# A change to a kernel

A Trainium2 kernel in raw Bass. Each change is traced through the code before it is run; then its result is given, and at the end why.

## The inputs

From the reference program:

~~~python
D_MODEL = 1024
BATCH = 1
SEQ = 256
DEPTH = 2
CTX_LEN = 256
GRID_W = 64
N_EVEN = (DEPTH + 1) // 2
N_ODD = DEPTH // 2
EPS = 1e-6
LRU_WIDTH = D_MODEL
LRU_BLOCKS = 16
LRU_BLOCK = LRU_WIDTH // LRU_BLOCKS
LRU_C = 8.0
CONV_WIDTH = 4
CONV_LEFT = 2
DN_HEADS = 8
DN_DK = 128
DN_DV = 128
DN_CHUNK = 64
DN_QKV = DN_HEADS * (2 * DN_DK + DN_DV)
GATE_COL_SCALE = 0.1
EVEN_SPLITS = [LRU_WIDTH, 2 * LRU_WIDTH, 2 * LRU_WIDTH + DN_QKV, 2 * LRU_WIDTH + DN_QKV + DN_HEADS * DN_DV,
               2 * LRU_WIDTH + DN_QKV + DN_HEADS * DN_DV + 2 * DN_HEADS]
EVEN_IN_COLS = 2 * LRU_WIDTH + DN_QKV + DN_HEADS * DN_DV + 4 * DN_HEADS
EVEN_MIX = LRU_WIDTH + DN_HEADS * DN_DV
N_Q_HEADS = 8
N_KV_HEADS = 4
Q_PER_KV = N_Q_HEADS // N_KV_HEADS
HEAD_DIM = 128
ROPE_AXIS_DIM = HEAD_DIM // 2
ROPE_THETA = 10000.0
Q_BLOCK = 128
ATT_COLS = (N_Q_HEADS + 2 * N_KV_HEADS) * HEAD_DIM
D_FF = 4 * D_MODEL
kernel_name = 'hybrid_rglru_gdn_gqa_prefix_dit'
F32 = jnp.float32
~~~

The reference program's inputs, by name, type and shape:

~~~text
x: float32 [1, 256, 1024]
c: float32 [1, 1024]
ctx: float32 [1, 256, 1024]
c_ctx: float32 [1024]
norm_mix_g: float32 [2, 1024]
norm_mlp_g: float32 [2, 1024]
w_mod: float32 [2, 1024, 6144]
b_mod: float32 [2, 6144]
mlp_w1: float32 [2, 1024, 4096]
mlp_w2: float32 [2, 4096, 1024]
even_w_in: float32 [1, 1024, 6176]
lru_conv_w: float32 [1, 4, 1024]
lru_conv_b: float32 [1, 1024]
lru_w_a: float32 [1, 2, 16, 64, 64]
lru_b_a: float32 [1, 2, 1024]
lru_w_i: float32 [1, 2, 16, 64, 64]
lru_b_i: float32 [1, 2, 1024]
lru_lambda: float32 [1, 2, 1024]
dn_conv_w: float32 [1, 4, 3072]
dn_a_log: float32 [1, 2, 8]
dn_dt_bias: float32 [1, 2, 8]
dn_norm_g: float32 [1, 128]
even_w_out: float32 [1, 2048, 1024]
attn_w_qkv: float32 [1, 1024, 2048]
attn_q_norm_g: float32 [1, 128]
attn_k_norm_g: float32 [1, 128]
attn_w_o: float32 [1, 1024, 1024]
final_norm_g: float32 [1024]
~~~

## The kernel

This version passes the check below. Parts that the changes do not touch are left out, as marked.

~~~python
from contextlib import ExitStack
import numpy as np
import concourse.bass as bass
from concourse import mybir
F32 = mybir.dt.float32
F32R = mybir.dt.float32r
ACT = mybir.ActivationFunctionType
ALU = mybir.AluOpType
ENG = mybir.EngineType
P = 128
D = 1024
KT = D // P
T = 512
CTX = 256
NT = T // P
# ... lines 16 to 22 left out
MOD_BATCH, MOD_ALL = 8, 48
PRIME_SPLIT, PRIME_EVAC, PRIME_SLOT, PRIME_MOD, PRIME_HID = 4, 4, 2, 4, 4
CONST_AT = {}
def make_consts():
# ... lines 27 to 36 left out
    half = P // 4
# ... lines 38 to 72 left out
        for half in (0, 1):
# ... lines 74 to 89 left out
def build(nc, a, out):
    ctx = ExitStack()
    with ctx:
# ... lines 93 to 114 left out
        beta = place("beta", [NT, 16])
        gate_raw = place("gate_raw", [NT, 32])
        g_log = place("g_log", [NT, 16])
        neg_eg = place("neg_eg", [NT, 16])
        e_rest = place("e_rest", [NT, 16])
# ... lines 120 to 132 left out
        qkv = F("qkv", 0, [24, T])
# ... lines 134 to 155 left out
        d_n = F("d_n", 80, [2, 4, P])
        d_t = F("d_t", 84, [2, 4, P])
        d_tt = F("d_tt", 88, [2, 4, P])
        d_at = F("d_at", 92, [2, 4, P])
        d_gu = F("d_gu", 96, [2, 4, P])
        d_vd = F("d_vd", 96, [2, 4, P])
        d_dt = F("d_dt", 100, [2, 4, P])
        d_vn = F("d_vn", 100, [2, 4, P])
        d_eg = F("d_eg", 104, [2, 4, P])
        d_qd = F("d_qd", 108, [2, 4, P])
        d_s = F("d_s", 112, [2, 4, P])
        d_r = F("d_r", 116, [2, 4, P])
        d_pc = F("d_pc", 120, [2, 4, P // 2])
# ... lines 169 to 171 left out
        k_tok = at("k_tok", mod_off + 8192, [2, 4, P])
        v_tok = at("v_tok", mod_off + 8192 + 4096, [2, 4, P])
# ... lines 174 to 191 left out
        bank = [ctx.enter_context(nc.psum_tensor(f"bank{i}", [P, 512], F32)) for i in range(8)]
        MODB, X0, X1, X2 = 4, 5, 6, 7
        def C(name):
            lo_, hi_ = CONST_AT[name]
            return cst[:, lo_:hi_]
# ... lines 197 to 238 left out
        l2 = {x: sem(f"l2_{x}") for x in ("sq", "ss", "rs", "out")}
# ... lines 240 to 243 left out
        p_tok, a_tok = sem("p_tok"), sem("a_tok")
        v_gu = sem("v_gu")
        p_dt, a_dt = sem("p_dt"), sem("a_dt")
        p_kk = sem("p_kk")
        v_n = sem("v_n")
        v_tt = sem("v_tt")
        p_x1, a_t1 = sem("p_x1"), sem("a_t1")
        v_at = sem("v_at")
        p_ks = sem("p_ks")
        v_r = sem("v_r")
        p_p, v_pc = sem("p_p"), sem("v_pc")
        p_tp, v_t = sem("p_tp"), sem("v_t")
        p_x, a_tt = sem("p_x"), sem("a_tt")
        p_vn, v_vn, v_vd = sem("p_vn"), sem("v_vn"), sem("v_vd")
        p_o, a_o, v_o = sem("p_o"), sem("a_o"), sem("v_o")
        p_s, v_s = sem("p_s"), sem("v_s")
        v_s0 = sem("v_s0")
# ... lines 261 to 263 left out
        p_pt, a_pt, p_pv, a_ah, v_al = sem("p_pt"), sem("a_pt"), sem("p_pv"), sem("a_ah"), sem("v_al")
        v_y, p_y, a_y, s_out = sem("v_y"), sem("p_y"), sem("a_y"), sem("s_out")
        norm_sems = {}
        for n in ("mix0", "mlp0", "mix1", "mlp1", "fin"):
            norm_sems[n] = {x: sem(f"{n}_{x}") for x in ("sq", "ss", "rt", "t", "hi", "lo")}
# ... lines 269 to 279 stand in the diff
                return v_.rearrange("p a (b two s) -> p (a b) two s", two=2, s=s_)[:, :, g]
            return v_.rearrange("p (b two s) -> p b two s", two=2, s=s_)[:, :, g]
        block = ctx.enter_context(nc.Block())
        w_dram = {"w_in": a["even_w_in"][0], "w_out": a["even_w_out"][0], "w_qkv": a["attn_w_qkv"][0], "w_o": a["attn_w_o"][0],
                  "w1_0": a["mlp_w1"][0], "w1_1": a["mlp_w1"][1], "w2_0": a["mlp_w2"][0], "w2_1": a["mlp_w2"][1]}
        @block.sync
        def _(sp):
            def rows(dst, r0, src, n):
                sp.dma_start(dst[r0:r0 + n, :], src).then_inc(s_in, 16)
# ... lines 289 to 323 left out
            for s in ORDER:
# ... lines 325 to 331 left out
                if s["name"] == "up00":
                    sp.wait_ge(mod_t, MOD_ALL // MOD_BATCH)
# ... lines 334 to 342 left out
                if s["name"] == "out":
# ... lines 344 to 347 left out
                    sp.wait_ge(mod_used, 2 * MOD_ALL + PRIME_MOD)
# ... lines 349 to 357 left out
        def _(pool):
# ... lines 359 to 361 left out
        def _(act):
# ... lines 363 to 368 left out
            def mod_copy(b):
                act.wait_ge(mod_used, 2 * MOD_BATCH * (b + 1) + PRIME_MOD)
                act.activation(mod_row[:, :], bank[MODB][:, :], ACT.Copy).then_inc(mod_rows, 1)
# ... lines 372 to 444 left out
            def norm(sems_, layer, which, c0, before=None):
                n = T - c0
                segs = [x for x in SEGS if x[1] >= c0]
                for k in range(KT):
                    if before:
                        act.wait_ge(evac_done, 2 * SEG[before]["pair"] + k + 1 + PRIME_EVAC)
                    act.activation(n_sq[:, k, 0:n], xT[:, k, c0:T], ACT.Square).then_inc(sems_["sq"], 1)
                act.preload_act_table_set("natural_log_exp_and_others")
                act.wait_ge(sems_["ss"], KT)
                alink(act.activation(n_rt[:, 0:n], bank[X0][:, 0:n], ACT.Ln, scale=1.0 / D, bias=C("eps")))
                act.activation(n_rs[:, 0:n], n_rt[:, 0:n], ACT.Exp, scale=-0.5).then_inc(sems_["rt"], 1)
# ... lines 456 to 461 left out
                for k in range(KT):
                    act.wait_ge(sems_["t"], k + 1)
                    for v, t0, t1 in segs:
                        sh = modv[:, layer, 3 * which, k, v:v + 1]
                        act.activation(h_hi[:, k, t0:t1], n_t[:, k % 4, t0 - c0:t1 - c0], ACT.Identity, bias=sh)\
                           .then_inc(sems_["hi"], 1)
# ... lines 468 to 470 left out
            for k in range(0, KT, 2):
                act.wait_ge(s_xps, k + 1)
                act.activation(xT[:, k], bank[X1][:, :], ACT.Copy).then_inc(s_xa, 1)
# ... lines 474 to 477 left out
            act.activation(wg_hi[:, :, :], wg[:, :, :], ACT.Copy).then_inc(s_gate, 1)
# ... lines 479 to 482 left out
            act.activation(gate_raw[:, :, :], gp, ACT.Copy).then_inc(s_gate, 1)
# ... lines 484 to 488 left out
            act.activation(gate_bias[:, 1, :], gate_bias[:, 1, :], ACT.Exp).then_inc(s_gate, 1)
# ... lines 490 to 492 left out
            act.activation(e_rest[:, :, :], bank[X1][:, 64:128].rearrange("p (n c) -> p n c", c=16), ACT.Exp).then_inc(s_gate, 1)
            for b in range(4):
# ... lines 495 to 506 left out
                for d in range(2):
                    for tt in range(2):
# ... lines 509 to 512 left out
                        act.activation(l_a[:, j], l_a[:, j], ACT.Exp, scale=cc).then_inc(l_exp, 1)
                act.wait_ge(l_w, b + 1)
                act.activation(l_t[:, :, :], l_t[:, :, :], ACT.Sqrt, scale=-1.0).then_inc(l_sqrt, 1)
            def rstd(sems_, tiles, scale):
                act.preload_act_table_set("natural_log_exp_and_others")
                for i in range(len(tiles) + 1):
                    if i < len(tiles):
                        if i >= 2:
                            act.wait_ge(sems_["ss"], i - 1)
                        x_, n = tiles[i]
                        act.activation(sq2[:, i % 2, 0:n], x_, ACT.Square).then_inc(sems_["sq"], 1)
                    if i >= 1:
                        j = i - 1
                        n = tiles[j][1]
                        act.wait_ge(sems_["ss"], j + 1)
                        if j >= 2:
                            act.wait_ge(sems_["out"], j - 1)
                        alink(act.activation(rt2[:, j % 2, 0:n], bank[(X0, X1)[j % 2]][:, 0:n], ACT.Ln, scale=scale, bias=C("eps")))
                        act.activation(rs2[:, j % 2, 0:n], rt2[:, j % 2, 0:n], ACT.Exp, scale=-0.5).then_inc(sems_["rs"], 1)
# ... lines 532 to 570 stand in the diff
            for t_ in range(16):
                if t_ == 8:
                    rstd(dnn, [(qkv[:, 16 + h], T) for h in range(8)], 1.0 / P)
                if t_ >= 8:
                    act.wait_ge(dnn["out"], t_ - 8 + 1)
                act.activation(mix_hi[:, t_], xc[:, t_] if t_ < 8 else qkv[:, 8 + t_], ACT.Copy).then_inc(s_mix_hi, 1)
            segment(SEG["out"])
            def mlp(layer, last):
                nm = f"mlp{layer}"
                norm(norm_sems[nm], layer, 1, 0 if layer == 0 else CTX, ("out", "wo")[layer])
                for half in (0, 1):
                    segment(SEG[f"up{layer}{half}"])
# ... lines 583 to 589 left out
            for h in range(4):
                act.wait_ge(p_v1, h + 1)
                act.activation(v1_tok[:, h].rearrange("p a c -> p (a c)"), bank[(X2, 3)[h % 2]][:, :], ACT.Copy).then_inc(a_v1, 1)
            def heads_out(h):
                act.wait_ge(p_pv, 2 * h + 2)
                act.activation(att_hi[:, h, CTX:T], bank[(X0, X1)[h % 2]][:, 0:T - CTX], ACT.Copy).then_inc(a_ah, 1)
            for i in range(17):
# ... lines 597 to 602 left out
                if i >= 1:
# ... lines 604 to 607 left out
                    act.activation(probT[:, j % 2].rearrange("p a c -> p (a c)"), bank[2 + j % 2][:, :], ACT.Copy).then_inc(a_pt, 1)
# ... lines 609 to 614 left out
            for i in range(4):
                act.wait_ge(p_y, i + 1)
                act.activation(o_tok[:, i // 2, (i % 2) * 512:(i % 2) * 512 + 512], bank[i][:, :], ACT.Copy).then_inc(a_y, 1)
        @block.vector
        def _(dve):
            dve.sem_inc(split_done, PRIME_SPLIT)
            dve.sem_inc(evac_done, PRIME_EVAC)
            dve.sem_inc(hid_done, PRIME_HID)
            def link(ins):
                dcount[0] += 1
                ins.then_inc(link_d, 1)
                dve.wait_ge(link_d, dcount[0])
            def split_lo(u, j):
                dve.wait_ge(hi_ready, u + 1)
                dve.tensor_tensor(w_lo[:, j % SPLIT], raw[:, j % RAW], w_hi[:, j % SPLIT].bitcast(F32),
                                  ALU.subtract).then_inc(split_done, 1)
# ... lines 631 to 634 left out
            def segment(s, last=False):
                per_body = 2 * s["upp"]
                name = s["name"]
                def evac(it, pair):
                    ps_done = it * per_body + (s["unit"] + (pair + 1) * s["upp"] + PRIME_SLOT)
                    if name in ("xr", "qkv"):
                        buf, cn, nt_, base_, cb = (xc, "conv_w", 8, 0, 0) if name == "xr" else (qkv, "dn_conv", 24, 8, 24)
                        cb = 2 * s["pair"]
                        for n, (j, o0, i0, w_) in enumerate(((1, 1, 0, 255), (0, 2, 0, 254), (3, 0, 1, 255))):
                            for t in range(2):
# ... lines 645 to 651 left out
                                ins = dve.scalar_tensor_tensor(
# ... lines 653 to 672 left out
                    else:
# ... lines 674 to 676 left out
                        for t in range(2):
                            tl = it * 4 + (2 * pair + t)
                            for v, t0, t1 in SEGS:
# ... lines 680 to 682 left out
                                ins = dve.scalar_tensor_tensor(
# ... lines 684 to 703 left out
            def evac_mod(b):
                dve.wait_ge(mod_t, b + 1)
                for half in range(2):
                    t_ = 16 * b + 8 * half
                    ps = bank[MODB][:, 256 * half:256 * half + 256].rearrange("p (i g w) -> p g i w", i=2, g=4)[:, :, :, 0:2]
                    b_ = V("b_mod", t_, 8).rearrange("p (g i) -> p g i", i=2).unsqueeze(3).to_broadcast([P, 4, 2, 2])
                    o_ = modv[:, :, :, :, :].rearrange("p l a k v -> p (l a k) v")[:, t_:t_ + 8]
                    link(dve.tensor_tensor(o_.rearrange("p (g i) v -> p g i v", i=2), ps, b_, ALU.add))
                dve.sem_inc(s_mod, 1)
# ... lines 713 to 716 left out
            def norm(sems_, layer, which, c0):
                n = T - c0
                segs = [x for x in SEGS if x[1] >= c0]
                dve.wait_ge(sems_["rt"], 1)
                if which is None:
                    return
                def scaled(k):
                    if k >= 4:
                        dve.wait_ge(sems_["lo"], k - 3)
                    for i, (v, t0, t1) in enumerate(segs):
                        ins = dve.scalar_tensor_tensor(out=n_t[:, k % 4, t0 - c0:t1 - c0], in0=xT[:, k, t0:t1],
                                                       scalar=gain[:, layer, which, k, v:v + 1],
                                                       in1=n_rs[:, t0 - c0:t1 - c0], op0=ALU.mult, op1=ALU.mult)
                    ins.then_inc(sems_["t"], 1)
                def low(k):
                    dve.wait_ge(sems_["hi"], len(segs) * (k + 1))
                    for v, t0, t1 in segs:
                        ins = dve.scalar_tensor_tensor(out=h_lo[:, k, t0:t1], in0=n_t[:, k % 4, t0 - c0:t1 - c0],
                                                       scalar=modv[:, layer, 3 * which, k, v:v + 1],
                                                       in1=h_hi[:, k, t0:t1].bitcast(F32), op0=ALU.add, op1=ALU.subtract)
                    ins.then_inc(sems_["lo"], 1)
# ... lines 738 to 746 left out
            dve.tensor_copy(vec[:, VEC_C:VEC_C + 96], bank[X0][:, 2 * P:2 * P + 96]).then_inc(s_vec, 1)
            for k in range(1, KT, 2):
                dve.wait_ge(s_xps, k + 1)
                dve.tensor_copy(xT[:, k], bank[X2][:, :]).then_inc(s_xd, 1)
# ... lines 751 to 757 left out
            dve.tensor_tensor(wg_lo[:, :, :], wg[:, :, :], wg_hi[:, :, :].bitcast(F32), ALU.subtract).then_inc(s_gate, 1)
# ... lines 759 to 770 left out
            link(dve.tensor_tensor(sp_a[:, :], sp_a[:, :], sp_b[:, :], ALU.mult))
            link(dve.tensor_tensor(sp_b[:, :], sp_a[:, :], sp_a[:, :], ALU.mult))
            link(dve.tensor_scalar(sp_p[:, :], sp_b[:, :], 1.0 / 17, None, ALU.mult))
            for n in range(15, 1, -2):
                link(dve.scalar_tensor_tensor(out=sp_p[:, :], in0=sp_p[:, :], scalar=1.0 / n, in1=sp_b[:, :], op0=ALU.add,
                                              op1=ALU.mult))
            link(dve.scalar_tensor_tensor(out=sp_p[:, :], in0=sp_p[:, :], scalar=1.0, in1=sp_a[:, :], op0=ALU.add, op1=ALU.mult))
            link(dve.tensor_scalar(sp_x[:, :], sp_x[:, :], 0.0, None, ALU.max))
            link(dve.scalar_tensor_tensor(out=sp_x[:, :], in0=sp_p[:, :], scalar=2.0, in1=sp_x[:, :], op0=ALU.mult, op1=ALU.add))
            link(dve.scalar_tensor_tensor(out=g_log[:, :, :], in0=sp_x[:, 0:64].rearrange("p (n c) -> p n c", c=16), scalar=-1.0,
                                          in1=gate_bias[:, 1, :].unsqueeze(1).to_broadcast([P, NT, 16]), op0=ALU.mult,
                                          op1=ALU.mult))
# ... lines 783 to 788 stand in the diff
                                         op1=ALU.mult).then_inc(l_w, 1)
                for d in range(2):
                    ins = dve.tensor_tensor(l_i[:, 2 * d:2 * d + 2], l_i[:, 2 * d:2 * d + 2], xc[:, 2 * b:2 * b + 2], ALU.mult)
                link(ins)
                dve.wait_ge(l_sqrt, b + 1)
                link(dve.tensor_tensor(l_i[:, :, :], l_i[:, :, :], l_t[:, :, :], ALU.mult))
                for tt in range(2):
                    dve.tensor_tensor_scan(l_q[:, tt], l_a[:, tt], l_i[:, tt], 0.0, ALU.mult, ALU.add)
                    j = 2 + tt
                    ins = dve.tensor_tensor_scan(l_q[:, j, CTX - 1::-1], l_a[:, j, CTX - 1::-1], l_i[:, j, CTX - 1::-1],
                                                 0.0, ALU.mult, ALU.add)
                link(ins)
                for tt in range(2):
                    j = 2 + tt
                    ins = dve.tensor_tensor_scan(l_q[:, j, T - 1:CTX - 1:-1], l_a[:, j, T - 1:CTX - 1:-1],
                                                 l_i[:, j, T - 1:CTX - 1:-1], l_q[:, j, 0:1], ALU.mult, ALU.add)
# ... lines 805 to 902 stand in the diff
            make_gain(1, 1)
            for t_ in range(8):
                dve.wait_ge(s_mix_hi, t_ + 1)
                dve.tensor_tensor(mix_lo[:, t_], xc[:, t_], mix_hi[:, t_].bitcast(F32), ALU.subtract).then_inc(s_mix_lo, 1)
            for h in range(8):
                dve.wait_ge(dnn["rs"], h + 1)
                y_ = qkv[:, 16 + h]
                link(dve.scalar_tensor_tensor(out=y_, in0=y_, scalar=V("dn_g"), in1=rs2[:, h % 2], op0=ALU.mult, op1=ALU.mult))
                dve.tensor_tensor(y_, y_, siluz[:, h], ALU.mult).then_inc(dnn["out"], 1)
            for h in range(8):
                dve.wait_ge(s_mix_hi, 9 + h)
                dve.tensor_tensor(mix_lo[:, 8 + h], qkv[:, 16 + h], mix_hi[:, 8 + h].bitcast(F32), ALU.subtract)\
# ... lines 915 to 925 left out
            for i in range(12):
                dve.wait_ge(qkn["rs"], i + 1)
                y_, n, gn = (q1[:, i], T - CTX, "q_g") if i < 8 else (k1[:, i - 8], T, "k_g")
# ... lines 929 to 931 left out
            for i in range(6):
                b_ = i % 2
                y_ = q1[:, 2 * i:2 * i + 2, :] if i < 4 else k1[:, 2 * i - 8:2 * i - 6, CTX:T]
# ... lines 935 to 938 left out
                dve.tensor_tensor(y_, rope_a[:, b_], rope_b[:, b_], ALU.add).then_inc(v_rope, 1)
            def head_low(h):
                dve.wait_ge(a_ah, h + 1)
                dve.tensor_tensor(att_lo[:, h, CTX:T], bank[(X0, X1)[h % 2]][:, 0:T - CTX], att_hi[:, h, CTX:T].bitcast(F32),
                                  ALU.subtract).then_inc(v_al, 1)
# ... lines 944 to 962 left out
        def _(pe):
            pe.sem_inc(slot_free, PRIME_SLOT)
            pe.sem_inc(mod_used, PRIME_MOD)
# ... lines 966 to 973 left out
            def mod_flip(b):
                pe.wait_ge(mod_rows, b + 1)
                for i in range(4):
                    mm = pe.transpose(bank[MODB][:, i * P:(i + 1) * P], mod_row[:, i * P:(i + 1) * P], C("ident"))
                mm.then_inc(mod_t, 1)
            mod_next = [0]
            def mod_filler(n):
                for _ in range(n):
                    m = mod_next[0]
                    b, c = m // (2 * MOD_BATCH), m // 2 % MOD_BATCH
                    if b and m % (2 * MOD_BATCH) == 0:
                        pe.wait_ge(s_mod, b)
                    mod_unit(m, m % RAW, c % 4, c // 4 * UNIT_C)
                    mod_next[0] += 1
            def segment(s, hi, lo, n0, ready=None):
                per_body = 2 * s["upp"]
# ... lines 990 to 1011 left out
            def sumsq(sems_, n):
                for k in range(KT):
                    pe.wait_ge(sems_["sq"], k + 1)
                    pe.matmul(bank[X0][:, 0:n], C("ones"), n_sq[:, k, 0:n], start=(k == 0), stop=(k == KT - 1))\
                      .then_inc(sems_["ss"], 1)
# ... lines 1017 to 1019 left out
            pe.transpose(bank[X0][:, 2 * P:2 * P + 96], rowsC[0:96, :], C("ident")[0:96, 0:96]).then_inc(s_rows, 1)
# ... lines 1021 to 1053 left out
            for t_ in range(8):
                if t_ >= 1:
                    pe.wait_ge(l_sig, 4 * t_)
                for d in range(2):
                    for g in range(2):
                        mm = pe.matmul(bank[2 * d + g][:, :], lru_w[:, 2 * d + g, t_], xc[:, t_], start=True, stop=True)
                mm.then_inc(s_lps, 1)
# ... lines 1061 to 1176 stand in the diff
            segment(SEG["out"], mix_hi, mix_lo, 0)
            def mlp(layer, last):
                nm, n0 = f"mlp{layer}", 0 if layer == 0 else CTX
                sumsq(norm_sems[nm], T - n0)
                for half in (0, 1):
                    s_ = SEG[f"up{layer}{half}"]
                    segment(s_, h_hi, h_lo, n0, normed(nm) if half == 0 else None)
                    segment(SEG[f"down{layer}{half}"], hid_hi, hid_lo, n0,
# ... lines 1185 to 1199 left out
            for i in range(6):
                if i >= 2:
                    pe.wait_ge(v_rope, i - 1)
                y_ = q1[:, 2 * i:2 * i + 2, :] if i < 4 else k1[:, 2 * i - 8:2 * i - 6, CTX:T]
                pe.matmul(bank[i % 2][:, :], C("rot"), y_, start=True, stop=True).then_inc(p_rot, 1)
            pe.wait_ge(v_rope, 6)
            pe.wait_ge(a_v1, 4)
            def scores(i):
                if i >= 2:
                    pe.wait_ge(a_ex, i - 1)
                h, qt = i // 2, i % 2
                pe.matmul(bank[i % 2][:, :], q1[:, h, qt * P:(qt + 1) * P], k1[:, h // 2], start=True, stop=True).then_inc(p_sc, 1)
# ... lines 1212 to 1261 left out
~~~

## The check

Each version is built for the chip and then run in the instruction-level simulator with its race detector on. The run must end, and the outputs must be finite and agree with the reference within bounds. A version can fail by a data race, a semaphore race, a deadlock, NaN or inf, wrong values, a read of memory that it has not written, or a refusal by the build. The simulator fills memory that was never written with NaN and refuses most reads of bytes that still belong to an earlier tile.

## Change 1, to the kernel above

~~~diff
--- before.py
+++ after.py
@@ -269,11 +269,17 @@
         dcount = [0]
         acount = [0]
         STEPS = [(hg, st, (st, (1, 0, 3, 2)[st])) for hg in range(2) for st in range(4)]
-        MOD_TURN = {2: 3, 5: 4}
+        HALVES = 2 * len(STEPS)
+        MOD_TURN = 8
         LEVELS = (2, 4, 8, 16, 32, 64)
         BA, BB, BC = (0, 2), (1, 3), (X0, X1)
-        def lev(ss, l, g):
-            return (ss * len(LEVELS) + l) * 2 + g + 1
+        def half(q):
+            hg, st, chunk = STEPS[q // 2]
+            return q % 2, 4 * hg, st, chunk[q % 2]
+        def lev(q, l):
+            return q * len(LEVELS) + l + 1
+        def out_count(q):
+            return 2 * (q // 4) + q % 2 + 1
         def half_cols(buf, g, a_, s_):
             v_ = buf[:, g, a_] if a_ is not None else buf[:, g]
             if a_ is None:
@@ -532,39 +538,50 @@
             act.wait_ge(l_out, 8)
             act.wait_ge(evac_done, 2 * SEG["out"]["pair"] + PRIME_EVAC)
             act.wait_ge(s_silu, 24)
+            mod_copy(2)
             rstd(l2, [(qkv[:, t_], T) for t_ in range(16)], 1.0)
-            mod_copy(2)
-            for ss, (hg, st, chunk) in enumerate(STEPS):
-                if ss in MOD_TURN:
-                    mod_copy(MOD_TURN[ss])
-                seg_ = st // 2
-                if st % 2 == 0:
-                    for i in range(4):
-                        n = i // 2
-                        act.wait_ge(p_tok, (ss // 2) * 4 + i + 1)
-                        dst = (k_tok, v_tok)[i % 2][:, n].rearrange("p a c -> p (a c)")
-                        act.activation(dst, bank[(X2, X0)[i % 2]][:, :], ACT.Copy).then_inc(a_tok, 1)
-                for g in range(2):
-                    q_ = 2 * ss + g
-                    act.wait_ge(p_dt, q_ + 1)
-                    if ss >= 1:
-                        act.wait_ge(v_s, q_ - 1)
-                    act.activation(d_dt[:, g].rearrange("p a c -> p (a c)"), bank[BA[g]][:, :], ACT.Exp)
-                    act.activation(d_eg[:, g].rearrange("p a c -> p (a c)"), bank[BB[g]][:, :], ACT.Exp).then_inc(a_dt, 1)
-                for g in range(2):
-                    q_ = 2 * ss + g
-                    act.wait_ge(p_x1, q_ + 1)
-                    act.activation(d_t[:, g].rearrange("p a c -> p (a c)"), bank[BB[g]][:, :], ACT.Copy).then_inc(a_t1, 1)
+            mod_copy(3)
+            def flat(ap):
+                return ap.rearrange("p a c -> p (a c)")
+            def tokens(i):
+                act.wait_ge(p_tok, i + 1)
+                act.activation(flat((v_tok, k_tok)[i % 4 // 2][:, i % 2]), bank[X2][:, :], ACT.Copy).then_inc(a_tok, 1)
+            def decays(q):
+                g = q % 2
+                act.wait_ge(p_dt, q + 1)
+                if q >= 2:
+                    act.wait_ge(v_s, q - 1)
+                act.activation(flat(d_dt[:, g]), bank[BA[g]][:, :], ACT.Exp)
+                act.activation(flat(d_eg[:, g]), bank[BB[g]][:, :], ACT.Exp).then_inc(a_dt, 1)
+            def pairs(q):
+                act.wait_ge(p_x1, q + 1)
+                act.activation(flat(d_t[:, q % 2]), bank[BB[q % 2]][:, :], ACT.Copy).then_inc(a_t1, 1)
+            tokens(0)
+            tokens(1)
+            decays(0)
+            pairs(0)
+            for q in range(HALVES + 1):
+                this, tail, prep = q < HALVES, q >= 1, q + 1 < HALVES
+                if q == MOD_TURN:
+                    mod_copy(4)
                 for l in range(len(LEVELS)):
-                    for g in range(2):
-                        act.wait_ge(p_x, lev(ss, l, g))
-                        act.activation(d_tt[:, g].rearrange("p a c -> p (a c)"), bank[BB[g]][:, :], ACT.Copy).then_inc(a_tt, 1)
-                if st % 2 == 0:
-                    for g in range(2):
-                        act.wait_ge(p_o, 2 * ss + g + 1)
-                        n = chunk[g]
-                        act.activation(qkv[:, 16 + 4 * hg:20 + 4 * hg, n * P:(n + 1) * P],
-                                       bank[BB[g]][:, :].rearrange("p (a c) -> p a c", a=4), ACT.Copy).then_inc(a_o, 1)
+                    if this and l in (2, 4) and q % 4 == 0:
+                        tokens(q + 1 + l // 2)
+                    if prep and l in (2, 4) and q % 4 == 3:
+                        tokens(q + l // 2)
+                    if this:
+                        act.wait_ge(p_x, lev(q, l))
+                        act.activation(flat(d_tt[:, q % 2]), bank[BB[q % 2]][:, :], ACT.Copy).then_inc(a_tt, 1)
+                    if l == 1 and tail:
+                        g, h0, st, n = half(q - 1)
+                        if st % 2 == 0:
+                            act.wait_ge(p_o, q)
+                            act.activation(qkv[:, 16 + h0:20 + h0, n * P:(n + 1) * P],
+                                           bank[BB[g]][:, :].rearrange("p (a c) -> p a c", a=4), ACT.Copy).then_inc(a_o, 1)
+                    if l == 2 and prep:
+                        decays(q + 1)
+                    if l == 4 and prep:
+                        pairs(q + 1)
             mod_copy(5)
             act.wait_ge(v_o, 8)
             act.wait_ge(v_s, 16)
@@ -783,6 +800,8 @@
             dve.tensor_scalar(lru_c, lru_c, -LRU_C, None, ALU.mult).then_inc(s_gate, 1)
             segment(SEG["yr"])
             for b in range(4):
+                if b == 3:
+                    evac_mod(1)
                 dve.wait_ge(l_exp, 4 * (b + 1))
                 link(dve.tensor_tensor(l_q[:, :, :], l_a[:, :, :], l_a[:, :, :], ALU.mult))
                 dve.scalar_tensor_tensor(out=l_t[:, :, :], in0=l_q[:, :, :], scalar=1.0, in1=l_t[:, :, :], op0=ALU.add,
@@ -805,98 +824,126 @@
                 link(ins)
                 link(dve.tensor_tensor(l_q[:, 0:2], l_q[:, 0:2], l_q[:, 2:4], ALU.add))
                 dve.tensor_tensor(xc[:, 2 * b:2 * b + 2], l_q[:, 0:2], gy[:, 2 * b:2 * b + 2], ALU.mult).then_inc(l_out, 2)
-                if b == 2:
-                    evac_mod(1)
             dve.wait_ge(s_gate, 7)
             link(dve.tensor_scalar(neg_eg[:, :, :], neg_eg[:, :, :], -1.0, None, ALU.mult))
+            evac_mod(2)
             for t_ in range(16):
                 dve.wait_ge(l2["rs"], t_ + 1)
                 dve.scalar_tensor_tensor(out=qkv[:, t_], in0=qkv[:, t_], scalar=float(P) ** -0.5 if t_ < 8 else 1.0,
                                          in1=rs2[:, t_ % 2], op0=ALU.mult, op1=ALU.mult).then_inc(l2["out"], 1)
-            evac_mod(2)
-            for ss, (hg, st, chunk) in enumerate(STEPS):
-                heads = slice(4 * hg, 4 * hg + 4)
-                def cols(buf, g):
-                    n = chunk[g]
-                    return buf[:, n, 8 * g + 4 * hg:8 * g + 4 * hg + 4].unsqueeze(2).to_broadcast([P, 4, P])
-                def mask(name, w_=P):
-                    return C(name).unsqueeze(1).to_broadcast([P, 4, w_])
-                def flat(ap):
-                    return ap.rearrange("p a c -> p (a c)")
-                def ps4(b_, c0_=0, w_=P):
-                    return bank[b_][:, c0_:c0_ + 4 * w_].rearrange("p (a c) -> p a c", a=4)
+            evac_mod(3)
+            def cols(buf, q):
+                g, h0, st, n = half(q)
+                return buf[:, n, 8 * g + h0:8 * g + h0 + 4].unsqueeze(2).to_broadcast([P, 4, P])
+            def mask(name, w_=P):
+                return C(name).unsqueeze(1).to_broadcast([P, 4, w_])
+            def ps4(b_, c0_=0, w_=P):
+                return bank[b_][:, c0_:c0_ + 4 * w_].rearrange("p (a c) -> p a c", a=4)
+            def log_gates(q):
+                g, h0, st, n = half(q)
                 if st == 0:
-                    if ss:
-                        dve.wait_ge(p_s, 2 * ss)
-                    link(dve.memset(d_s[:, :, :, :], 0.0))
-                    if ss == 0:
-                        dve.wait_ge(l2["out"], 16)
-                        dve.sem_inc(v_s0, 1)
-                for g in range(2):
-                    if ss:
-                        dve.wait_ge(p_s, 2 * ss - 1 + g)
-                    dve.tensor_tensor(d_gu[:, g], mask(("le", "ge")[g]), cols(g_log, g), ALU.mult).then_inc(v_gu, 1)
-                for g in range(2):
-                    q_ = 2 * ss + g
-                    dve.wait_ge(a_dt, q_ + 1)
-                    dve.wait_ge(p_kk, 2 * q_ + 1)
-                    for a_ in range(4):
-                        ins = dve.scalar_tensor_tensor(out=d_n[:, g, a_], in0=bank[BC[g]][:, a_ * P:(a_ + 1) * P],
-                                                       scalar=beta[:, chunk[g], 8 * g + 4 * hg + a_:8 * g + 4 * hg + a_ + 1],
-                                                       in1=d_dt[:, g, a_], op0=ALU.mult, op1=ALU.mult)
-                    ins.then_inc(v_n, 1)
-                    dve.wait_ge(v_n, q_ + 1)
-                    link(dve.tensor_tensor(d_r[:, g], d_n[:, g], mask(("pair_f", "pair_r")[g]), ALU.mult))
-                    dve.tensor_tensor(d_tt[:, g], mask("ident"), d_r[:, g], ALU.subtract).then_inc(v_tt, 1)
-                for g in range(2):
-                    q_ = 2 * ss + g
-                    n = chunk[g]
-                    dve.wait_ge(p_kk, 2 * q_ + 2)
-                    link(dve.tensor_tensor(d_at[:, g], ps4(BA[g]), d_dt[:, g], ALU.mult))
-                    dve.tensor_tensor(d_qd[:, g], qkv[:, heads, n * P:(n + 1) * P], d_eg[:, g], ALU.mult)
-                    dve.tensor_tensor(d_at[:, g], d_at[:, g], mask(("le", "ge")[g]), ALU.mult).then_inc(v_at, 1)
+                    link(dve.memset(d_s[:, g], 0.0))
+                if q >= 2:
+                    dve.wait_ge(p_s, q - 1)
+                dve.tensor_tensor(d_gu[:, g], mask(("le", "ge")[g]), cols(g_log, q), ALU.mult).then_inc(v_gu, 1)
+            def system(q):
+                g, h0, st, n = half(q)
+                dve.wait_ge(a_dt, q + 1)
+                dve.wait_ge(p_kk, 2 * q + 1)
+                for a_ in range(4):
+                    c_ = 8 * g + h0 + a_
+                    ins = dve.scalar_tensor_tensor(out=d_n[:, g, a_], in0=bank[BC[g]][:, a_ * P:(a_ + 1) * P],
+                                                   scalar=beta[:, n, c_:c_ + 1], in1=d_dt[:, g, a_], op0=ALU.mult, op1=ALU.mult)
+                ins.then_inc(v_n, 1)
+            def pairs(q):
+                g = q % 2
+                dve.wait_ge(v_n, q + 1)
+                link(dve.tensor_tensor(d_r[:, g], d_n[:, g], mask(("pair_f", "pair_r")[g]), ALU.mult))
+                dve.tensor_tensor(d_tt[:, g], mask("ident"), d_r[:, g], ALU.subtract).then_inc(v_tt, 1)
+            def scores(q):
+                dve.wait_ge(p_kk, 2 * q + 2)
+                link(dve.tensor_tensor(d_at[:, q % 2], ps4(BA[q % 2]), d_dt[:, q % 2], ALU.mult))
+            def decayed_q(q):
+                g, h0, st, n = half(q)
+                dve.tensor_tensor(d_qd[:, g], qkv[:, h0:h0 + 4, n * P:(n + 1) * P], d_eg[:, g], ALU.mult)
+            def masked_scores(q):
+                g = q % 2
+                dve.tensor_tensor(d_at[:, g], d_at[:, g], mask(("le", "ge")[g]), ALU.mult).then_inc(v_at, 1)
+            def rest_of_v(q):
+                g, h0, st, n = half(q)
+                dve.wait_ge(p_ks, q + 1)
+                dve.wait_ge(a_tok, q // 4 * 4 + 2)
+                for a_ in range(4):
+                    c_ = 8 * g + h0 + a_
+                    ins = dve.scalar_tensor_tensor(out=d_r[:, g, a_], in0=bank[BC[g]][:, a_ * P:(a_ + 1) * P],
+                                                   scalar=neg_eg[:, n, c_:c_ + 1], in1=v_tok[:, n % 2, a_],
+                                                   op0=ALU.mult, op1=ALU.add)
+                ins.then_inc(v_r, 1)
+            def values(q):
+                g = q % 2
+                dve.wait_ge(p_vn, q + 1)
+                dve.tensor_tensor(d_vn[:, g], ps4(BA[g]), cols(beta, q), ALU.mult).then_inc(v_vn, 1)
+                dve.wait_ge(v_vn, q + 1)
+                dve.tensor_tensor(d_vd[:, g], d_vn[:, g], cols(e_rest, q), ALU.mult).then_inc(v_vd, 1)
+            def add_output(q):
+                g, h0, st, n = half(q)
+                dve.wait_ge(p_o, q + 1)
+                dve.wait_ge(a_o, 2 * (q // 4) + 2)
+                y_ = qkv[:, 16 + h0:20 + h0, n * P:(n + 1) * P]
+                dve.tensor_tensor(y_, y_, ps4(BB[g]), ALU.add).then_inc(v_o, 1)
+            def state(q):
+                g = q % 2
+                dve.wait_ge(p_s, q + 1)
+                last_col = (P - 1, 0)[g]
+                for a_ in range(4):
+                    ins = dve.scalar_tensor_tensor(out=d_s[:, g, a_], in0=d_s[:, g, a_],
+                                                   scalar=d_eg[:, g, a_, last_col:last_col + 1],
+                                                   in1=bank[BC[g]][:, a_ * P:(a_ + 1) * P], op0=ALU.mult, op1=ALU.add)
+                ins.then_inc(v_s, 1)
+                dve.wait_ge(v_s, q + 1)
+            dve.wait_ge(l2["out"], 16)
+            dve.sem_inc(v_s0, 1)
+            log_gates(0)
+            system(0)
+            pairs(0)
+            scores(0)
+            decayed_q(0)
+            masked_scores(0)
+            for q in range(HALVES + 1):
+                this, tail, prep = q < HALVES, q >= 1, q + 1 < HALVES
+                g = q % 2
                 for l, s_ in enumerate(LEVELS):
-                    for g in range(2):
-                        dve.wait_ge(p_p, lev(ss, l, g))
+                    if this:
+                        dve.wait_ge(p_p, lev(q, l))
                         dve.tensor_tensor(d_pc[:, g], ps4(BA[g], 0, P // 2), mask(f"m{s_}_" + "fr"[g], P // 2), ALU.mult)\
                            .then_inc(v_pc, 1)
-                    if l == 0:
-                        for g in range(2):
-                            dve.wait_ge(p_ks, 2 * ss + g + 1)
-                            dve.wait_ge(a_tok, 4 * (ss // 2 + 1))
-                            for a_ in range(4):
-                                c_ = 8 * g + 4 * hg + a_
-                                ins = dve.scalar_tensor_tensor(out=d_r[:, g, a_], in0=bank[BC[g]][:, a_ * P:(a_ + 1) * P],
-                                                               scalar=neg_eg[:, chunk[g], c_:c_ + 1], in1=v_tok[:, chunk[g] % 2, a_],
-                                                               op0=ALU.mult, op1=ALU.add)
-                            ins.then_inc(v_r, 1)
-                    for g in range(2):
-                        dve.wait_ge(p_tp, lev(ss, l, g))
+                    if l == 0 and this:
+                        rest_of_v(q)
+                    if l == 2 and tail:
+                        state(q - 1)
+                    if l == 2 and prep:
+                        log_gates(q + 1)
+                    if l == 3 and prep:
+                        system(q + 1)
+                    if l == 4 and prep:
+                        scores(q + 1)
+                    if l == 5 and prep:
+                        masked_scores(q + 1)
+                    if this:
+                        dve.wait_ge(p_tp, lev(q, l))
                         y_ = half_cols(d_t, g, None, s_)
                         x_ = bank[BA[g]][:, 256:512].rearrange("p (b s) -> p b s", s=s_)
                         dve.tensor_tensor(y_, y_, x_, ALU.subtract).then_inc(v_t, 1)
-                if ss in MOD_TURN:
-                    evac_mod(MOD_TURN[ss])
-                for g in range(2):
-                    dve.wait_ge(p_vn, 2 * ss + g + 1)
-                    dve.tensor_tensor(d_vn[:, g], ps4(BA[g]), cols(beta, g), ALU.mult).then_inc(v_vn, 1)
-                    dve.wait_ge(v_vn, 2 * ss + g + 1)
-                    dve.tensor_tensor(d_vd[:, g], d_vn[:, g], cols(e_rest, g), ALU.mult).then_inc(v_vd, 1)
-                for g in range(2):
-                    dve.wait_ge(p_s, 2 * ss + g + 1)
-                    last_col = (P - 1, 0)[g]
-                    for a_ in range(4):
-                        ins = dve.scalar_tensor_tensor(out=d_s[:, g, a_], in0=d_s[:, g, a_],
-                                                       scalar=d_eg[:, g, a_, last_col:last_col + 1],
-                                                       in1=bank[BC[g]][:, a_ * P:(a_ + 1) * P], op0=ALU.mult, op1=ALU.add)
-                    ins.then_inc(v_s, 1)
-                    dve.wait_ge(v_s, 2 * ss + g + 1)
-                if st % 2 == 1:
-                    for g in range(2):
-                        n = chunk[g]
-                        y_ = qkv[:, 16 + 4 * hg:20 + 4 * hg, n * P:(n + 1) * P]
-                        dve.wait_ge(a_o, 2 * (ss // 2) + 2)
-                        dve.tensor_tensor(y_, y_, ps4(BB[g]), ALU.add).then_inc(v_o, 1)
+                    if l == 0 and tail:
+                        values(q - 1)
+                    if l == 1 and tail and half(q - 1)[2] % 2 == 1:
+                        add_output(q - 1)
+                    if l == 1 and q == MOD_TURN:
+                        evac_mod(4)
+                    if l == 3 and prep:
+                        pairs(q + 1)
+                    if l == 4 and prep:
+                        decayed_q(q + 1)
             evac_mod(5)
             make_gain(0, 1)
             make_gain(1, 0)
@@ -1061,116 +1108,142 @@
                 if t_ == 4:
                     mod_flip(1)
                 mod_filler((0, 7, 3, 6, 0, 0, 0, 16)[t_])
-            def sums(sems_, widths):
+            def sums(sems_, widths, filler=0):
                 for i, n in enumerate(widths):
                     pe.wait_ge(sems_["sq"], i + 1)
                     if i >= 2:
                         pe.wait_ge(sems_["rs"], i - 1)
                     pe.matmul(bank[(X0, X1)[i % 2]][:, 0:n], C("ones"), sq2[:, i % 2, 0:n], start=True, stop=True)\
                       .then_inc(sems_["ss"], 1)
+                    mod_filler(filler)
             pe.wait_ge(s_gate, 7)
-            sums(l2, [T] * 16)
+            mod_flip(2)
+            sums(l2, [T] * 16, 1)
             pe.wait_ge(l2["rs"], 16)
-            mod_flip(2)
+            mod_flip(3)
             pe.wait_ge(v_s0, 1)
-            for ss, (hg, st, chunk) in enumerate(STEPS):
-                fill = (0,) * 5 if ss in MOD_TURN else (2, 2, 2, 1, 1)
-                def feat(tile0, a_, g):
-                    n = chunk[g]
-                    return qkv[:, tile0 + 4 * hg + a_, n * P:(n + 1) * P]
-                if st % 2 == 0:
-                    for i in range(4):
-                        n = st + i // 2
-                        if i >= 2:
-                            pe.wait_ge(a_tok, (ss // 2) * 4 + i - 1)
-                        elif ss:
-                            pe.wait_ge(v_s, 2 * ss)
-                            pe.wait_ge(v_o, 2 * (ss // 2))
-                        for a_ in range(4):
-                            mm = pe.transpose(bank[(X2, X0)[i % 2]][:, a_ * P:(a_ + 1) * P],
-                                              qkv[:, (8, 16)[i % 2] + 4 * hg + a_, n * P:(n + 1) * P], C("ident"))
-                        mm.then_inc(p_tok, 1)
-                for g in range(2):
-                    pe.wait_ge(v_gu, 2 * ss + g + 1)
-                    if ss:
-                        pe.wait_ge(a_o, 2 * ((ss + 1) // 2))
-                        if ss >= 2:
-                            pe.wait_ge(v_o, 2 * (ss // 2))
-                    gu = d_gu[:, g].rearrange("p a c -> p (a c)")
-                    pe.matmul(bank[BA[g]][:, :], C(("gt", "lt")[g]), gu, start=True, stop=True)
-                    pe.matmul(bank[BB[g]][:, :], C("ones"), gu, start=True, stop=True).then_inc(p_dt, 1)
-                if ss in MOD_TURN:
-                    mod_flip(MOD_TURN[ss])
-                mod_filler(fill[0])
-                for g in range(2):
-                    q_ = 2 * ss + g
-                    if st % 2 == 0:
-                        pe.wait_ge(a_tok, 4 * (ss // 2 + 1))
-                    if ss:
-                        pe.wait_ge(v_s, q_ - 1)
-                    for a_ in range(4):
-                        mm = pe.matmul(bank[BC[g]][:, a_ * P:(a_ + 1) * P], feat(8, a_, g), feat(8, a_, g), start=True, stop=True)
-                    mm.then_inc(p_kk, 1)
-                    pe.wait_ge(a_dt, q_ + 1)
-                    for a_ in range(4):
-                        mm = pe.matmul(bank[BA[g]][:, a_ * P:(a_ + 1) * P], feat(8, a_, g), feat(0, a_, g), start=True, stop=True)
-                    mm.then_inc(p_kk, 1)
-                mod_filler(fill[1])
-                for g in range(2):
-                    pe.wait_ge(v_tt, 2 * ss + g + 1)
-                    for a_ in range(4):
-                        mm = pe.transpose(bank[BB[g]][:, a_ * P:(a_ + 1) * P], d_tt[:, g, a_], C("ident"))
-                    mm.then_inc(p_x1, 1)
-                for g in range(2):
-                    for a_ in range(4):
-                        mm = pe.matmul(bank[BC[g]][:, a_ * P:(a_ + 1) * P], feat(8, a_, g), d_s[:, g, a_], start=True, stop=True)
-                    mm.then_inc(p_ks, 1)
-                mod_filler(fill[2])
-                def first_product(l, g):
-                    for a_ in range(4):
-                        mm = pe.matmul(bank[BA[g]][:, a_ * 64:a_ * 64 + 64], d_n[:, g, a_], half_cols(d_t, g, a_, LEVELS[l]),
-                                       start=True, stop=True)
-                    mm.then_inc(p_p, 1)
-                for g in range(2):
-                    pe.wait_ge(a_t1, 2 * ss + g + 1)
-                    pe.wait_ge(v_at, 2 * ss + g + 1)
-                    first_product(0, g)
+            def feat(tile0, a_, q):
+                g, h0, st, n = half(q)
+                return qkv[:, tile0 + h0 + a_, n * P:(n + 1) * P]
+            def four(b_, lhsT, rhs, c0_=0, w_=P):
+                for a_ in range(4):
+                    mm = pe.matmul(bank[b_][:, c0_ + a_ * w_:c0_ + (a_ + 1) * w_], lhsT(a_), rhs(a_), start=True, stop=True)
+                return mm
+            def tokens(i):
+                q = i // 4 * 4
+                g, h0, st, n = half(q)
+                n += i % 2
+                if i:
+                    pe.wait_ge(a_tok, i)
+                if i % 4 < 2 and q:
+                    pe.wait_ge(v_r, q)
+                for a_ in range(4):
+                    mm = pe.transpose(bank[X2][:, a_ * P:(a_ + 1) * P],
+                                      qkv[:, (16, 8)[i % 4 // 2] + h0 + a_, n * P:(n + 1) * P], C("ident"))
+                mm.then_inc(p_tok, 1)
+            def decays(q):
+                g = q % 2
+                pe.wait_ge(v_gu, q + 1)
+                if q >= 2:
+                    pe.wait_ge((a_o, v_o)[half(q - 2)[2] % 2], out_count(q - 2))
+                gu = d_gu[:, g].rearrange("p a c -> p (a c)")
+                pe.matmul(bank[BA[g]][:, :], C(("gt", "lt")[g]), gu, start=True, stop=True)
+                pe.matmul(bank[BB[g]][:, :], C("ones"), gu, start=True, stop=True).then_inc(p_dt, 1)
+            def k_k(q):
+                if q >= 2:
+                    pe.wait_ge(v_s, q - 1)
+                four(BC[q % 2], lambda a_: feat(8, a_, q), lambda a_: feat(8, a_, q)).then_inc(p_kk, 1)
+            def k_q(q):
+                pe.wait_ge(a_dt, q + 1)
+                four(BA[q % 2], lambda a_: feat(8, a_, q), lambda a_: feat(0, a_, q)).then_inc(p_kk, 1)
+            def pairs(q):
+                pe.wait_ge(v_tt, q + 1)
+                for a_ in range(4):
+                    mm = pe.transpose(bank[BB[q % 2]][:, a_ * P:(a_ + 1) * P], d_tt[:, q % 2, a_], C("ident"))
+                mm.then_inc(p_x1, 1)
+            def k_state(q):
+                four(BC[q % 2], lambda a_: feat(8, a_, q), lambda a_: d_s[:, q % 2, a_]).then_inc(p_ks, 1)
+            def first_product(q, l):
+                g = q % 2
+                if l == 0:
+                    pe.wait_ge(a_t1, q + 1)
+                    pe.wait_ge(v_at, q + 1)
+                four(BA[g], lambda a_: d_n[:, g, a_], lambda a_: half_cols(d_t, g, a_, LEVELS[l]), 0, 64).then_inc(p_p, 1)
+            def second_product(q, l):
+                g = q % 2
+                pe.wait_ge(v_pc, lev(q, l))
+                if l:
+                    pe.wait_ge(a_tt, lev(q, l - 1))
+                four(BA[g], lambda a_: d_tt[:, g, a_], lambda a_: d_pc[:, g, a_], 256, 64).then_inc(p_tp, 1)
+            def flip(q, l):
+                pe.wait_ge(v_t, lev(q, l))
+                if l + 1 < len(LEVELS):
+                    first_product(q, l + 1)
+                for a_ in range(4):
+                    mm = pe.transpose(bank[BB[q % 2]][:, a_ * P:(a_ + 1) * P], d_t[:, q % 2, a_], C("ident"))
+                mm.then_inc(p_x, 1)
+            def values(q):
+                g = q % 2
+                pe.wait_ge(a_tt, lev(q, len(LEVELS) - 1))
+                pe.wait_ge(v_r, q + 1)
+                four(BA[g], lambda a_: d_tt[:, g, a_], lambda a_: d_r[:, g, a_]).then_inc(p_vn, 1)
+            def outputs(q):
+                g = q % 2
+                pe.wait_ge(v_vn, q + 1)
+                for a_ in range(4):
+                    o_ = bank[BB[g]][:, a_ * P:(a_ + 1) * P]
+                    pe.matmul(o_, d_vn[:, g, a_], d_at[:, g, a_], start=True, stop=False)
+                    mm = pe.matmul(o_, d_s[:, g, a_], d_qd[:, g, a_], start=False, stop=True)
+                mm.then_inc(p_o, 1)
+            def state(q):
+                g, h0, st, n = half(q)
+                pe.wait_ge(v_vd, q + 1)
+                pe.wait_ge(a_tok, q // 4 * 4 + 4)
+                four(BC[g], lambda a_: k_tok[:, n % 2, a_], lambda a_: d_vd[:, g, a_]).then_inc(p_s, 1)
+            tokens(0)
+            tokens(1)
+            decays(0)
+            k_k(0)
+            k_q(0)
+            pairs(0)
+            k_state(0)
+            first_product(0, 0)
+            for q in range(HALVES + 1):
+                this, tail, prep = q < HALVES, q >= 1, q + 1 < HALVES
                 for l in range(len(LEVELS)):
-                    for g in range(2):
-                        pe.wait_ge(v_pc, lev(ss, l, g))
-                        if l:
-                            pe.wait_ge(a_tt, lev(ss, l - 1, g))
-                        for a_ in range(4):
-                            mm = pe.matmul(bank[BA[g]][:, 256 + a_ * 64:256 + a_ * 64 + 64], d_tt[:, g, a_], d_pc[:, g, a_],
-                                           start=True, stop=True)
-                        mm.then_inc(p_tp, 1)
-                    for g in range(2):
-                        pe.wait_ge(v_t, lev(ss, l, g))
-                        if l + 1 < len(LEVELS):
-                            first_product(l + 1, g)
-                        for a_ in range(4):
-                            mm = pe.transpose(bank[BB[g]][:, a_ * P:(a_ + 1) * P], d_t[:, g, a_], C("ident"))
-                        mm.then_inc(p_x, 1)
-                for g in range(2):
-                    pe.wait_ge(a_tt, lev(ss, len(LEVELS) - 1, g))
-                    pe.wait_ge(v_r, 2 * ss + g + 1)
-                    for a_ in range(4):
-                        mm = pe.matmul(bank[BA[g]][:, a_ * P:(a_ + 1) * P], d_tt[:, g, a_], d_r[:, g, a_], start=True, stop=True)
-                    mm.then_inc(p_vn, 1)
-                mod_filler(fill[3])
-                for g in range(2):
-                    pe.wait_ge(v_vn, 2 * ss + g + 1)
-                    for a_ in range(4):
-                        o_ = bank[BB[g]][:, a_ * P:(a_ + 1) * P]
-                        pe.matmul(o_, d_vn[:, g, a_], d_at[:, g, a_], start=True, stop=False)
-                        mm = pe.matmul(o_, d_s[:, g, a_], d_qd[:, g, a_], start=False, stop=True)
-                    mm.then_inc(p_o, 1)
-                    pe.wait_ge(v_vd, 2 * ss + g + 1)
-                    for a_ in range(4):
-                        mm = pe.matmul(bank[BC[g]][:, a_ * P:(a_ + 1) * P], k_tok[:, chunk[g] % 2, a_], d_vd[:, g, a_],
-                                       start=True, stop=True)
-                    mm.then_inc(p_s, 1)
-                mod_filler(fill[4])
+                    if this:
+                        second_product(q, l)
+                    if l == 0 and tail:
+                        values(q - 1)
+                    if l == 1 and tail:
+                        outputs(q - 1)
+                    if l in (2, 4) and this:
+                        if q % 4 == 0:
+                            tokens(q + 1 + l // 2)
+                        elif q % 4 == 3 and prep:
+                            tokens(q + l // 2)
+                        else:
+                            mod_filler(1)
+                    if l == 3 and prep:
+                        k_k(q + 1)
+                    if l == 5 and prep:
+                        k_state(q + 1)
+                    if this:
+                        flip(q, l)
+                    if l == 0 and q == MOD_TURN:
+                        mod_flip(4)
+                    elif l == 0 and this:
+                        mod_filler(1)
+                    if l == 1 and tail:
+                        state(q - 1)
+                    if l == 2 and prep:
+                        decays(q + 1)
+                    if l == 3 and prep:
+                        k_q(q + 1)
+                    if l == 4 and prep:
+                        pairs(q + 1)
+                    if l == 5 and prep:
+                        first_product(q + 1, 0)
             mod_flip(5)
             sums(dnn, [T] * 8)
             pe.wait_ge(s_mix_lo, 16)
~~~

### Trace

1. The diff, hunk by hunk.
 - Helpers: `HALVES = 16`, `MOD_TURN = 8`, `half(q)`, `lev(q, l)`, `out_count(q)`.
 - ACT: `mod_copy(2)` moves before the l2 `rstd`, and `mod_copy(3)` comes after it. The step loop becomes `for q in range(HALVES + 1)` with `tokens`, `decays`, `pairs`. Tokens use X2 only.
 - DVE: `evac_mod(1)` moves from the end of b=2 to the top of b=3. `evac_mod(2)` and `evac_mod(3)` surround the l2 loop. Work of halves q-1, q and q+1 is interleaved over d_* and banks BA, BB, BC.
 - PE: `sums` gains `filler`, `mod_flip(2)` and `mod_flip(3)` move, the per-step `fill` tuple is replaced by single `mod_filler(1)` calls, and the loop is skewed in the same way.

2. `evac_mod(1)`: the end of trip 2 and the top of trip 3 are the same place in the DVE stream. It closes.

3. Does the early modulation chain close? ACT `mod_copy(2)` waits for mod_used 2*8*3+4 = 52, which is 48 units plus the priming of 4. PE issues the third batch at t_=7, then `mod_flip(2)` waits for mod_rows 3. DVE `evac_mod(2)` gives s_mod 3. The first unit inside `sums(l2, [T] * 16, 1)` has m=48, so b=3 and it waits for s_mod 3. DVE reaches that evacuation before its first `l2["rs"]` wait, so this holds. Sixteen fillers complete batch 3. `mod_copy(3)` waits for 68, `mod_flip(3)` for mod_rows 4, and `evac_mod(3)` gives s_mod 4 before `v_s0`.

4. Can overlapping halves overwrite a live operand? Take q=7 preparing half 8 (g=0) with tail half 6.
 - DVE runs `state(6)` at l=2, which waits for p_s 7 and then v_s 7. Only afterwards does `log_gates(8)` clear `d_s[:, 0]`. PE issued `outputs(6)` before `state(6)`. The Trainium skill's TensorE page states that matmuls start and complete in program order, so p_s covers the d_s read as well.
 - `d_gu`/`d_vd` share bytes: the write waits `p_s, q - 1` = 7, after the last d_vd read of that side.
 - `d_dt`/`d_vn` share bytes: ACT `decays(8)` waits for v_s 7, after p_o and p_s of half 6 and after the `d_eg` scalar reads.
 - `d_r`, `d_tt`, `d_n`, `d_at`, `d_qd` of side 0 were last read by PE for half 6, all before p_s 7. These close.

5. Banks. `decays(q)` rewrites BA and BB of its side after `(a_o, v_o)[half(q - 2)[2] % 2]` reaches `out_count(q - 2)`. Half 0 gives a_o 1, half 2 gives v_o 1, half 4 gives a_o 3 and half 7 gives v_o 4, matching the increments in order. The earlier BA reader, `values`, is covered because `outputs` waited for v_vn. `k_k` writes BC after v_s q-1. `k_q` writes BA after a_dt. `pairs` writes BB after v_tt, which follows `a_dt` on DVE. No unsynchronised bank shows.

6. Tokens. At q=0, tokens(2) and tokens(3) fall at l=2 and l=4. At q=3, tokens(4) and tokens(5) fall there and wait for v_r 4. DVE `rest_of_v(3)` ran at l=0, so v_tok is free. tokens(6) at q=4, l=2 follows PE `state(3)` at q=4, l=1, the last read of the old k_tok. `state(0)` at q=1 needs a_tok 4, given at q=0. Closed.

7. Cross-engine order in a middle trip, q=1 with q+1=2. DVE `log_gates(2)` at l=2 stands before its p_tp wait. PE `decays(2)` follows `flip(1, 2)`, and ACT copies p_x first, then `decays(2)`. DVE `system(2)` at l=3 needs a_dt 3 and p_kk 5. PE issues `k_k(2)` before `flip(1, 3)`. No cycle appears in this trip.

8. Does the filler total still equal the units? `MOD_ALL = 48` gives 96 units, and `if b and m % (2 * MOD_BATCH) == 0` waits for `s_mod` at each batch start. The opening lines for batch 0 are left out. However, `mod_flip(1)` at t_=4 needs mod_rows 2, hence mod_used 36, hence 32 units by then. The tuple supplies 0+7+3+6 = 16, so at least 16 came before. The lru loop gives 32 altogether. The removed code gave 8 in each of six steps, so 16+32+48 = 96, consistent with every batch wait. After the lru loop the new version stands at 48, and after `sums` at 64.

9. The new loop per q: one at l=0 (except q=8), plus one each at l=2 and l=4 unless tokens take the place.
 - q=0: 1; q=1: 3; q=2: 3; q=3: 1; q=4: 1; q=5: 3; q=6: 3; q=7: 1. The sum is 16, total 80. `mod_copy(4)` waits for 84, met.
 - q=8: 0, because of `mod_flip(4)` and tokens. q=9: 3; q=10: 3; q=11: 1; q=12: 1; q=13: 3; q=14: 3. The sum is 14, total 94.
 - q=15: `prep` is `16 < 16`, false, so `elif q % 4 == 3 and prep` fails and the `else` branch fills at l=2 and at l=4. With l=0 that is 3, total 97.
 - q=16: `this` is false, so 0.

10. What does the 97th call do? The call at q=15, l=4 has m=96, so b = 96 // 16 = 6 and m % 16 = 0. PE issues `pe.wait_ge(s_mod, 6)`. By then `evac_mod(0)` to `evac_mod(4)` have given 5. The sixth comes from `evac_mod(5)`, placed after the DVE loop and itself waiting for mod_t 6 from `mod_flip(5)`, which PE has after its own loop. PE waits before that flip.

11. Can DVE get round it? PE is stopped before `flip(15, 4)`, which contains `first_product(15, 5)`. DVE at q=15, l=5 waits for p_p lev(15, 5) = 96 and stays at 95. ACT waits for p_x lev(15, 4). All three stop, and weight loading for "out" does not feed s_mod. The cycle holds on every schedule.

12. Weighing: the overlap accesses in steps 4 to 6 close through p_s, v_s, a_dt and the output counts. The surplus unit is certain and gives a circular wait between PE and DVE late in the delta loop. The body of `mod_unit` is left out, but the wait comes before the call. The forecast is a deadlock.

Verdict before the run: it deadlocks (chance of passing: 4 in 100).

### Result

The version deadlocked.

~~~text
DeadlockException: Deadlock detected!
simulate(): machine quiescent with 12 timeline(s) still parked — deadlock:
  Core 0: DVE waits for PE, PE waits for DVE.
  The program has branches, so an instruction said to be still to come may never run.
  Core 0: DVE is stuck at I-5157 (TensorTensor, kernel.py:918): p_p (Sem173) is 95 and must be >= 96. PE I-10371 (Matmult, kernel.py:1130) would add 1, but comes 8 instructions after I-10362, where PE is stuck.
  Core 0: PE is stuck at I-10362 (EventSemaphore, just before kernel.py:1018): s_mod (Sem125) is 5 and must be >= 6. DVE I-5178 (EventSemaphore, just before kernel.py:732) would add 1, but comes 13 instructions after I-5157, where DVE is stuck.
  Core 0: PL is stuck at I-14021 (EventSemaphore, just after kernel.py:366): barrier_Pool_Activation_PE_DVE_SP_gather (Sem96) is 0 and must be >= 4. SP I-
~~~

## Trying a fix

Steps 9 to 11 already found this. PE's s_mod at 5, needing 6, is the 97th unit's batch wait at q=15, l=4; DVE's p_p at 95, needing 96, is first_product(15, 5) behind it. The else branch has to stop at 96 units.

~~~diff
--- before.py
+++ after.py
@@ -1223,5 +1223,5 @@
                         elif q % 4 == 3 and prep:
                             tokens(q + l // 2)
-                        else:
+                        elif mod_next[0] < 2 * MOD_ALL:
                             mod_filler(1)
                     if l == 3 and prep:
~~~

The count enters the loop at 64, reaches 80 before mod_copy(4) and 96 at q=15, l=2; the call at l=4 is now skipped. So mod_used ends at 100, which mod_copy(5) awaits, and no seventh batch opens. Units before the loop rest on left-out lines, though the message's place agrees. The tail trip q=16 was never reached, so a race there could still show; its waits on p_vn, p_o, p_s and v_s close on paper. Chance of passing: 86 in 100.

The patched version passed the check.

The run confirms the cause: with the last call skipped, the wait for a seventh batch is gone and the loop's tail ends without race or deadlock (the patched version was not run on a chip). The patch cures the fault and gives up only a call that had no unit to issue. That 48 units precede `sums` rests partly on left-out lines. A cap inside `mod_filler` would guard its other callers too.

## Why change 1 failed

Each engine runs its own stream and meets its waits in order, as the code and the message show; a wait cannot be met when the increment it needs stands, on another engine, after a wait that in turn needs an increment from behind the first. Before the change, six steps of 2+2+2+1+1 units and two of none spent the 48 that remained. A chip would hang too: the Trainium skill's page on debugging hangs lists an unsatisfiable set of semaphore waits as a cause.

The trace in hindsight. The forecast was right, and by the real cause; steps 8 to 11 decided it and hold. Step 8 inferred the 16 early units from left-out lines, using the wait of `mod_flip(1)` and the old total of 96; the reported `s_mod` wait agrees. Step 10 relied on the wait standing before `mod_unit`, whose body is left out. The failing run stopped before it could test all of the closures in steps 4 to 6; the patched version passes with that overlap unchanged.

To carry over. When a rescheduled loop hands out a fixed number of filler units, recount every call, including those whose `else` branch opens on the last trip because a `prep` flag turns false, and check what the first surplus unit waits for.
